# A change to a kernel

A Trainium2 kernel in Tile. Each change is traced through the code before it is run; then its result is given, and at the end why.

## The inputs

From the reference program:

~~~python
D_MODEL = 1024
BATCH = 1
SEQ = 256
DEPTH = 2
DEC_BATCH = 1
DEC_SEQ = 2048
PAST_LEN = 512
GRID_W = 64
N_MIXERS = 2
N_CONV_LAYERS = (DEPTH + 1) // 2
N_NA_LAYERS = DEPTH // 2
CONV_WIDTH = D_MODEL
CONV_K = 31
N_HEADS = 16
HEAD_DIM = D_MODEL // N_HEADS
NA_WIDTH = N_HEADS * HEAD_DIM
NA_ROW_WIN = 8
NA_COL_WIN = 16
Q_BLOCK = 128
EPS = 1e-6
NEG_INF = -1e30
kernel_name = 'hybrid_conv_natten_prefix_dit_step'
_drawn_inputs = setup_inputs
def setup_inputs(seed: int = 0) -> dict:
    key = jax.random.key(seed)
    ks = jax.random.split(key, 20)
    f32 = jnp.float32
    nrm = lambda k, shape, s: jax.random.normal(k, shape, f32) * s
    return {
        'x_prompt': nrm(ks[0], (BATCH, SEQ, D_MODEL), 1.0),
        'x_sample': nrm(ks[1], (DEC_BATCH, DEC_SEQ, D_MODEL), 1.0),
        'c': nrm(ks[2], (DEC_BATCH, D_MODEL), 1.0),
        'cache_k': nrm(ks[3], (DEC_BATCH, N_NA_LAYERS, PAST_LEN, N_HEADS, HEAD_DIM), 1.0),
        'cache_v': nrm(ks[4], (DEC_BATCH, N_NA_LAYERS, PAST_LEN, N_HEADS, HEAD_DIM), 1.0),
        'c_ctx': nrm(ks[5], (D_MODEL,), 1.0),
        'norm_g': 1.0 + nrm(ks[6], (DEPTH, D_MODEL), 0.02),
        'ada_w': nrm(ks[7], (DEPTH, D_MODEL, 3 * D_MODEL), 0.5 * D_MODEL ** -0.5),
        'ada_b': nrm(ks[8], (DEPTH, 3 * D_MODEL), 0.02),
        'conv_w_in': nrm(ks[9], (N_CONV_LAYERS, D_MODEL, 3 * CONV_WIDTH), D_MODEL ** -0.5),
        'conv_dw_w': nrm(ks[10], (N_CONV_LAYERS, CONV_K, CONV_WIDTH), CONV_K ** -0.5),
        'conv_dw_b': nrm(ks[11], (N_CONV_LAYERS, CONV_WIDTH), 0.02),
        'conv_ln_g': 1.0 + nrm(ks[12], (N_CONV_LAYERS, CONV_WIDTH), 0.02),
        'conv_ln_b': nrm(ks[13], (N_CONV_LAYERS, CONV_WIDTH), 0.02),
        'conv_w_out': nrm(ks[14], (N_CONV_LAYERS, CONV_WIDTH, D_MODEL), CONV_WIDTH ** -0.5),
        'na_w_in': nrm(ks[15], (N_NA_LAYERS, D_MODEL, 4 * NA_WIDTH), D_MODEL ** -0.5),
        'na_rpb': nrm(ks[16], (N_NA_LAYERS, N_HEADS, 2 * NA_ROW_WIN - 1, 2 * NA_COL_WIN - 1), 0.1),
        'na_w_out': nrm(ks[17], (N_NA_LAYERS, NA_WIDTH, D_MODEL), NA_WIDTH ** -0.5),
        'final_g': 1.0 + nrm(ks[18], (D_MODEL,), 0.02),
    }
def setup_inputs(seed=0):
    import zlib
    import numpy as np
    out = dict(_drawn_inputs(seed))
    spreads = {}
    factors = {'cache_k': 5.229,
     'cache_v': 4.376,
     'norm_g': 2.965,
     'conv_dw_b': 8.0,
     'conv_ln_g': 8.0,
     'conv_ln_b': 8.0,
     'na_rpb': 64.0,
     'final_g': 8.202}
    for name, (base, spread) in spreads.items():
        noise = np.random.default_rng([zlib.crc32(name.encode()), seed]).standard_normal(out[name].shape)
        drawn = base * np.exp(spread * noise) if base else spread * noise
        out[name] = __import__('jax').numpy.asarray(drawn.astype(out[name].dtype))
    for name, factor in factors.items():
        out[name] = (out[name] * factor).astype(out[name].dtype)
    return out
~~~

## The kernel

This version passes the check below. Parts that the changes do not touch are left out, as marked.

~~~python
import itertools
from contextlib import ExitStack
import numpy as np
import concourse.bass as bass
import concourse.tile as tile
from concourse import mybir
from concourse._compat import with_exitstack
from concourse.masks import make_identity
F32 = mybir.dt.float32
F32R = mybir.dt.float32r
BF16 = mybir.dt.bfloat16
AF = mybir.ActivationFunctionType
ALU = mybir.AluOpType
AX = mybir.AxisListType
P = 128
D = 1024
NK = D // P
NPR = 256
# ... lines 19 to 25 left out
NH = 16
DH = 64
# ... lines 28 to 57 left out
BIAS_ROWS = 2 * KR - 1
BIAS_COLS = 2 * KC - 1
BIAS_LEN = (BIAS_ROWS - 1) * BIAS_COLS + 48
RPB_PAD = 256
RPB_PITCH = NH * BIAS_ROWS * BIAS_COLS + 2 * RPB_PAD
KEY_ROWS = [(0, 11), (4, 15), (12, 15), (20, 12)]
CW = 8
JFIRST = [0, 1, 3, 4]
JKIND = [0, 1, 1, 2]
JBIAS = [16, 8, 8, 0]
GKIND = [0, 1, 1, 2]
class Kern:
    def __init__(self, ctx, tc, io):
        self.tc, self.nc, self.io = tc, tc.nc, io
        self.ctx = ctx
        self.tail = False
        self.pm, self.turn = [], 0
        self.cp = ctx.enter_context(tc.tile_pool(name="consts", bufs=1))
# ... lines 76 to 86 left out
        self.bm_d = d("bm_d", [NH, 3, P, 3, 480])
# ... lines 88 to 101 left out
    def t4(self, dt, name, shape=None):
        return self.sp.tile(shape or [P, NK, P], dt, tag="t4", name=name)
    def st(self, dt, name, shape):
        return self.sp.tile(shape, dt, tag="st", name=name)
    def slot(self, dt, name, shape, late=True):
        return (self.lp if late else self.rp).tile(shape, dt, tag="slot", name=name, bufs=4 if late else 3)
    def mm_bank(self, name, tag="mm"):
        return self.ps.tile([P, 512], F32, tag=tag, name=name, bufs=2)
# ... lines 110 to 113 left out
    def constants(self):
        nc, cp, io = self.nc, self.cp, self.io
# ... lines 116 to 122 left out
        self.cs = cp.tile([P, NK, 32], F32, tag="cs", name="cs")
# ... lines 124 to 127 left out
    def vectors(self, name, srcs, change=None):
# ... lines 129 to 139 left out
        def columns():
            if change:
                change(rows)
            pt = self.mm_bank(name + "_ps")
# ... lines 144 to 148 left out
    def more_constants(self):
        cp, io = self.cp, self.io
# ... lines 151 to 158 left out
    def conv_constants(self):
        nc, io = self.nc, self.io
# ... lines 161 to 169 left out
        pt = self.mm_bank("dw_ps", "tr")
# ... lines 171 to 178 left out
    def ada_chunk(self, i, c, late=True, early=False):
# ... lines 180 to 185 left out
        pm = self.pc.tile([P, 1024], F32, tag="acc", name=f"ada_ps{i}_{c}")[:, :512] if early else self.mm_bank(f"ada_ps{i}_{c}")
# ... lines 187 to 195 left out
        pt = self.mm_bank(f"adat_ps{i}_{c}", "tr" if early else "mm")
# ... lines 197 to 221 left out
        nc.scalar.activation(junk, xt, AF.Square, accum_out=r)
# ... lines 223 to 249 left out
        for _ in self.modulated_steps(*args):
            pass
    def modulated_steps(self, xts, layer, g, hi, lo, c0, name, rest, on_act=False, flush=(), wide=False):
        nc = self.nc
        n = P * len(xts)
        before = None
        for k in range(NK):
            pt = self.pc.tile([P, 1024], F32, tag="acc", name=f"{name}_t{k}") if wide and k % 3 == 2 else self.mm_bank(f"{name}_t{k}", "tr")
# ... lines 258 to 260 left out
            of = dict(scale=self.gs[layer][:, g, k : k + 1], bias=self.shift[layer][:, g, k : k + 1])
# ... lines 262 to 286 left out
    def raw(self, src, shape, name, hold=False):
        t = self.sp.tile(shape, F32, tag="raw", name=name)
# ... lines 289 to 292 left out
    def halves(self, src, shape, name):
        raw = self.raw(src, shape, name + "_w")
# ... lines 295 to 306 left out
    def conv_layer(self, part_a, part_b):
        nc, io = self.nc, self.io
# ... lines 309 to 311 left out
        A, B = [], []
# ... lines 313 to 319 left out
        for s in range(2 * NK):
# ... lines 321 to 350 left out
            own = st, ct
# ... lines 352 to 532 left out
        for j in range(2):
            st = {}
            def norm(st=st, j=j):
                if "g" not in st:
                    work, y = self.room
# ... lines 538 to 575 left out
        for _, _, f in sorted(events, key=lambda e: e[:2]):
            f()
    def norm_stages(self, src, t0, y, room=None, wide=False, early=False):
        nc = self.nc
        nm = f"ln_{src}{t0}"
        bank = lambda t: self.mm_bank(nm + t, "tr") if room or early else self.pc.tile([P, 512], F32, tag="ln", name=nm + t, bufs=2)
# ... lines 582 to 586 left out
            v, z = (self.xp.tile([P, NK, P], F32, tag="ln", name=nm + t, bufs=5) for t in ("_v", "_z"))
# ... lines 588 to 599 left out
        s1 = total(v, "s1")
        yield
        pm = bank("_mu")[:, :P]
        nc.tensor.matmul(pm, self.ones, s1, start=True, stop=True)
# ... lines 604 to 641 left out
        yh, yl = room[3:] if room else (self.t4(F32R, nm + t) for t in ("_yh", "_yl"))
# ... lines 643 to 647 left out
        for _ in self.norm_stages(src, t0, y, room):
            pass
        return y[0]
    def out_weight(self, w, name, res):
        nc = self.nc
        for k in range(NK):
            if k % 4 == 0:
                hi, lo = (self.slot(F32R, f"{name}_{s}{k}", [P, NK // 2, D]) for s in "hl")
            raw = self.raw(w[k * P : k * P + P, :], [P, D], f"{name}_raw{k}")
# ... lines 657 to 659 left out
            res[0].append(hi[:, k % 4, :])
            res[1].append(lo[:, k % 4, :])
            yield
    def conv_out(self, w, blocks, ready, res=None):
# ... lines 664 to 667 left out
        def prefetch():
            if todo:
                ready.append(self.conv_norm(*todo.pop(0)))
        while len(ready) < 2:
            prefetch()
        for src, t0, n in blocks:
            if prepare:
                b = self.hblock(1, src, t0, n, False)
                res.append(b)
            g = 0 if src == "p" else 1
            for s in range(0, n, 256):
                xts = []
                for u in range(2):
                    a = t0 + s + u * P
                    prefetch()
                    yh, yl = ready.pop(0)
                    xt = self.xp.tile([P, D], F32, tag="ln", name=f"x1_{src}{a}", bufs=5)
                    nc.sync.dma_start(xt, self.tok_rows(src, a, P))
                    for h in range(2):
                        cs = slice(h * 512, h * 512 + 512)
                        pm = self.mm_bank(f"co_{src}{a}_{h}")
                        for k in range(NK):
                            nc.tensor.matmul(pm, yh[:, k, :], wh[k][:, cs], start=k == 0, stop=False)
                            nc.tensor.matmul(pm, yh[:, k, :], wl[k][:, cs], start=False, stop=False)
                            nc.tensor.matmul(pm, yl[:, k, :], wh[k][:, cs], start=False, stop=k == NK - 1)
# ... lines 693 to 698 left out
                    if prepare:
                        xts.append(self.unit_rms(xt, f"n1_{src}{a}"))
# ... lines 701 to 703 left out
    def conv_out_pipeline(self, w, blocks, ready, ahead, res):
# ... lines 705 to 707 left out
        names = [(b[0], b[1] + s) for b, s in tiles] + list(ahead)
# ... lines 709 to 717 left out
        def quarter(i, h, q, pm):
            yh, yl = out[i][0]
            cs = slice(h * 512, h * 512 + 512)
            for k in range(4 * q, 4 * q + 4):
                nc.tensor.matmul(pm, yh[:, k, :], wh[k][:, cs], start=k == 0, stop=False)
                nc.tensor.matmul(pm, yh[:, k, :], wl[k][:, cs], start=False, stop=False)
            for k in range(4 * q, 4 * q + 4):
                nc.tensor.matmul(pm, yl[:, k, :], wh[k][:, cs], start=False, stop=k == NK - 1)
# ... lines 726 to 735 left out
        for i in range(len(tiles) + 2):
            src, a = names[i]
            run = i < len(tiles)
            if run:
                x1[i] = self.t4(F32, f"x1_{src}{a}", [P, D]) if i < 2 else self.xp.tile([P, D], F32, tag="ln", name=f"x1_{src}{a}", bufs=5)
# ... lines 741 to 757 left out
            scale = None
# ... lines 759 to 767 left out
            if last:
                scale = self.store_x1(i - 1, names[i - 1], x1, tiles, prep, res)
# ... lines 770 to 782 left out
            if scale:
                scale()
            norm(t + 1)
            more()
        for g in prep:
            for _ in g:
                pass
        return [out[i][0] for i in range(len(tiles), len(names))]
    def store_x1(self, i, name, x1, tiles, prep, res):
# ... lines 792 to 796 left out
        def scale():
            self.nc.gpsimd.tensor_scalar(out=x, in0=x, scalar1=r, scalar2=1.0, op0=ALU.mult, op1=ALU.mult)
            b, s = tiles[i]
            if s == 0:
                res.append(self.hblock(1, *b, False))
            if i % 2:
                h = res[-1]
                xts = [x1.pop(i - 1), x1.pop(i)]
                prep.append(self.modulated_steps(xts, 1, 0 if src == "p" else 1, h[3], h[4], s - P, f"m1_{src}{a - P}", self.rest_dve))
        return scale
    def input_sums(self, t0, res):
        nc, n = self.nc, HALF_SET
        h = {x: self.hb.tile([P, 2, NK // 2, n], F32R, tag=x, name=f"hb{t0}_{x}", bufs=1) for x in SUMS_OF_INPUTS}
        res.append((t0, h))
        for u in range(n // P):
            both = []
            for half in range(2):
                a = t0 + half * n + u * P
                nm = f"hb{a}"
                xt = self.xp.tile([P, D], F32, tag="ln", name=f"x1r_s{a}", bufs=4)
# ... lines 817 to 820 left out
                f = self.t4(F32, nm + "_f")
                for kk in range(2):
                    pt = self.mm_bank(f"{nm}_t{kk}", "tr")
                    for k in range(4 * kk, 4 * kk + 4):
                        nc.tensor.transpose(pt[:, (k % 4) * P : (k % 4 + 1) * P], xt[:, k * P : k * P + P], self.ident)
                    for k in range(4 * kk, 4 * kk + 4):
                        of = dict(scale=self.gs[1][:, 1, k : k + 1], bias=self.shift[1][:, 1, k : k + 1])
                        nc.scalar.activation(f[:, k], pt[:, (k % 4) * P : (k % 4 + 1) * P], AF.Identity, **of)
                both.append((f[:, :4], f[:, 4:]))
                yield
            (b11, b21), (b12, b22) = both
            t = [x for i in range(2) for x in self.two(self.t4(F32, f"hb{t0}_{u}_t{i}", [P, 2, 4, P]))]
            minus = lambda out, x, y: nc.vector.tensor_tensor(out=out, in0=x, in1=y, op=ALU.subtract)
            cs = slice(u * P, u * P + P)
            def split(name, f, on_pool):
                hi, lo = (h[name][:, s, :, cs] for s in range(2))
                if on_pool:
                    self.round_pool(hi, f)
                else:
                    nc.scalar.copy(hi, f)
                self.rest_dve(lo, f, hi)
            split("11", b11, True)
            minus(t[0], b12, b11)
            split("T1", t[0], False)
            minus(t[1], b22, t[0])
            split("T2", t[1], True)
            yield
            split("22", b22, False)
            minus(t[2], b22, b12)
            split("T3", t[2], True)
            split("21", b21, False)
            minus(t[3], b21, t[1])
            split("T4", t[3], True)
            yield
    def weight_sums(self, srcs, shape, pool, nm):
        nc = self.nc
        raws = []
        for i, src in enumerate(srcs):
            t = pool.tile([P, NK * P], F32, tag="raw", name=f"{nm}_r{i}", bufs=4)
            flat = t.rearrange("p (k n) -> p k n", n=src.shape[2])
            nc.sync.dma_start(flat, src)
            raws.append(flat)
# ... lines 863 to 865 left out
        a11, a12, a21, a22 = raws
        n = shape[1] * shape[2]
        def temps(i):
            if n == 512:
                if i % 2 == 0:
                    self.pair = self.two(self.sp.tile([P, 2] + shape[1:], F32, tag="raw", name=f"{nm}_s{i}"))
                return self.pair[i % 2]
            return self.sp.tile(shape, F32, tag="raw", name=f"{nm}_s{i}")
        def tt(i, x, y, op=ALU.subtract):
            t = temps(i)
            nc.vector.tensor_tensor(out=t, in0=x, in1=y, op=op)
            return t
        def split(x, dve):
            if n == 512:
                hi, lo = self.two(self.t4(F32R, nm + "_w", [P, 2] + shape[1:]))
            else:
                hi, lo = self.t4(F32R, nm + "_wh", shape), self.t4(F32R, nm + "_wl", shape)
            with self.tc.high_priority():
                nc.scalar.copy(hi, x)
                (self.rest_dve if dve else self.rest_pool)(lo, x, hi)
# ... lines 886 to 892 stand in the diff
        yield split(s4, True)
# ... lines 894 to 900 stand in the diff
        def load(upto):
            nonlocal loaded
            while loaded < min(upto, len(groups)):
                next(groups[loaded]["w"])
                loaded += 1
        load(1)
        for at, (g, i) in enumerate(todo):
            while len(made) <= min(at + ahead, len(todo) - 1):
                j = len(made)
                load(j // 7 + 1)
                made.append(next(todo[j][0]["w"]))
                if j % 7 == 6:
                    load(j // 7 + 2)
            w, made[at] = made[at], None
            g["product"](i, w)
            yield
    def rest_group(self, t0, h, pair, part, pool):
        nc, n = self.nc, HALF_SET
        w_in = self.io["na_w_in"][0]
        nm = f"ng{t0}_{pair}_{part}"
        cts = 2 * pair, 2 * pair + 1
        srcs = [w_in[:, part * D + ct * P : part * D + ct * P + P].rearrange("(k p) n -> p k n", p=P) for ct in cts]
        scale = -(DH ** -0.5) if part == 0 else None
        def put(f, i, half):
            self.rest_out(cts[i], part, t0 + half * n, f, f"{nm}_{i}{half}")
        def product(i, w):
# ... lines 927 to 934 left out
            self.combine(i, pm, kept, tile, put, scale)
        kept = {}
        return {"w": self.weight_sums(srcs, [P, 4, P], pool, nm), "product": product}
    def combine(self, i, pm, kept, tile, put, scale=None):
        nc = self.nc
        def keep(tag):
            t = kept[tag] = tile(tag)
            if scale:
                nc.scalar.activation(t, pm, AF.Copy, scale=scale)
            else:
                nc.scalar.copy(t, pm)
        def join(out, other):
            if scale:
                nc.vector.scalar_tensor_tensor(out=out, in0=pm, scalar=scale, in1=other, op0=ALU.mult, op1=ALU.add)
            else:
                nc.vector.tensor_tensor(out=out, in0=pm, in1=other, op=ALU.add)
        with self.tc.high_priority():
            if i == 0:
                keep("s1")
            elif i == 1:
                keep("s5")
            elif i == 2:
                t = kept["u2"] = tile("u2")
                join(t, kept["s1"])
# ... lines 959 to 966 left out
            elif i == 5:
                join(kept["s1"], kept["s1"])
            else:
                join(kept["u2"], kept["u2"])
        done = {3: ("u4", 0, 1), 4: ("s5", 1, 1), 5: ("s1", 0, 0), 6: ("u2", 1, 0)}.get(i)
# ... lines 972 to 976 left out
        for pool, bufs in self.pm:
            if at < bufs:
                return pool.tile([P, n], F32, tag="pm", name=name, bufs=bufs)
# ... lines 980 to 1006 left out
    def value_group(self, t0, h, g, pool):
        nc, n = self.nc, HALF_SET
        w_in = self.io["na_w_in"][0]
        nm = f"vg{t0}_{g}"
# ... lines 1011 to 1032 left out
    def rest_sums(self, block, pool):
        groups = [self.rest_group(*block, pair, part, pool) for pair in range(NK // 2) for part in (1, 0, 3)]
        return self.in_turn(groups, WEIGHTS_AHEAD["rest"])
    def value_sums(self, block, pool):
        return self.in_turn([self.value_group(*block, g, pool) for g in range(2)], WEIGHTS_AHEAD["values"])
    def spread_bias(self):
        src = self.io["rpb_pad"]
        n = src.shape[0]
        dst = self.rpb_d.rearrange("q x -> (q x)")
        to = bass.AP(dst.tensor, dst.offset, [[16 * RPB_PITCH + BIAS_COLS, 8], [RPB_PITCH + 1, 16], [1, n]])
        self.nc.scalar.dma_start(to, bass.AP(src.tensor, src.offset, [[0, 8], [0, 16], [1, n]]))
    def bias_rows(self, h):
        src = self.rpb_d.rearrange("q x -> (q x)")
        off = RPB_PAD + (h * BIAS_ROWS + KR - 1 - 4) * BIAS_COLS + KC - 1 - 16
        return bass.AP(src.tensor, src.offset + off, [[RPB_PITCH, P], [1, BIAS_LEN]])
    def na_values(self, blocks, then):
        nc, io = self.nc, self.io
        w_in = io["na_w_in"][0]
        def weights(c):
            wh, wl = [], []
            for q in range(2):
                nm = f"wv{c}_{q}_{blocks[0][0]}{blocks[0][1]}"
# ... lines 1055 to 1061 left out
        ahead = weights(0)
        for c in range(D // 256):
            wh, wl = ahead
            if c + 1 < D // 256:
                ahead = weights(c + 1)
# ... lines 1067 to 1078 left out
    def na_rest(self, blocks):
        nc, io = self.nc, self.io
        w_in = io["na_w_in"][0]
# ... lines 1082 to 1084 left out
        ahead = weight(*todo.pop(0))
        yield
        for ct in range(NK):
            rows = slice(ct * P, ct * P + P)
            for part in order(ct):
                w = ahead
                if todo:
                    ahead = weight(*todo.pop(0))
                for src, t0, n, hi, lo in blocks:
# ... lines 1094 to 1110 left out
                    with self.tc.high_priority():
                        nc.scalar.activation(fo, po, AF.Copy, scale=-(DH ** -0.5))
# ... lines 1113 to 1118 left out
    def store_values(self, c, src, t0, pm):
        nc = self.nc
        nm = f"v{c}_{src}{t0}"
        vt = self.st(F32R, nm, [P, 4, 2, DH])
        pv = pm.rearrange("p (h d) -> p h d", d=DH)
        hs = slice(4 * c, 4 * c + 4)
        if src == "p":
            v = self.st(F32, nm + "_f", [P, 4, DH])
            with self.tc.high_priority():
                nc.scalar.copy(v, pv)
            nc.sync.dma_start(self.io["new_cache_v"][0, 0, t0 : t0 + P, hs, :], v)
            self.round_pool(vt[:, :, 0], v)
            self.rest_pool(vt[:, :, 1], v, vt[:, :, 0])
            nc.sync.dma_start(self.vp_d[t0 : t0 + P, hs], vt.bitcast(F32))
            return
        with self.tc.high_priority():
            nc.scalar.copy(vt[:, :, 0], pv)
            self.rest_dve(vt[:, :, 1], pv, vt[:, :, 0])
        for i in range(P // GW):
            sl = slice(i * GW, i * GW + GW)
            self.out_queue(nc.scalar).dma_start(self.vs_d[:, t0 // GW + i, :, hs], vt[sl].bitcast(F32))
# ... lines 1140 to 1162 stand in the diff
        ap = raw[:, at : at + 1]
        return bass.AP(ap.tensor, ap.offset, [ap.ap[0], [CW, 4], [BIAS_COLS, R], [1, CW]])
    def out_queue(self, own):
        return own if self.tail else self.nc.sync
    def store_q(self, dst, rows, src, t0, n, f):
        nc = self.nc
        a = self.col(src, t0)
        if src == "p" or n == 512:
            self.out_queue(nc.gpsimd).dma_start(dst[rows, a : a + n], f)
            return
        g0 = self.col(src, t0 // 512 * 512)
        r0 = t0 % 512 // GW
        nr = n // GW
        d = dst[rows, g0 : g0 + 512].rearrange("p (j r c) -> p j (r c)", j=4, c=16)[:, :, r0 * 16 : (r0 + nr) * 16]
# ... lines 1177 to 1180 left out
    def keys(self, ct, src, t0, n, pm, nm):
        nc = self.nc
        kh, kl = (self.st(F32R, f"{nm}_{s}", [P, n]) for s in ("h", "l"))
        if src == "p":
# ... lines 1185 to 1188 left out
            pt = self.mm_bank(nm + "_t", "tr")
            for u in range(n // P):
                nc.tensor.transpose(pt[:, u * P : u * P + P], f[:, u * P : u * P + P], self.ident)
            o = self.st(F32, nm + "_o", [P, n])
            nc.vector.tensor_copy(o, pt[:, :n])
            nk = self.io["new_cache_k"][0, 0].rearrange("(u t) h d -> t u (h d)", t=P)
# ... lines 1195 to 1200 left out
    def store_keys(self, dst, ct, a, n, kh, kl):
        for i in range(2):
            h = 2 * ct + i
            sl = slice(i * DH, i * DH + DH)
            self.out_queue(self.nc.scalar).dma_start(dst[h, i, :, a : a + n], kh[sl, :].bitcast(F32))
            self.out_queue(self.nc.gpsimd).dma_start(dst[h, 1 - i, :, a : a + n], kl[sl, :].bitcast(F32))
    def context_keys(self):
        nc, io = self.nc, self.io
        src = io["cache_k"][0, 0].rearrange("(u t) h d -> u t (h d)", t=P)
        rows = []
        for u in range(NCTX // P):
            t = self.xp.tile([P, D], F32, tag="ln", name=f"ck{u}", bufs=4)
            nc.sync.dma_start(t, src[u])
            rows.append(t)
        for ct in range(NK):
            pt = self.mm_bank(f"ck_t{ct}", "tr")
            for u, t in enumerate(rows):
                nc.tensor.transpose(pt[:, u * P : u * P + P], t[:, ct * P : ct * P + P], self.ident)
            kh, kl = (self.st(F32R, f"ck_{s}{ct}", [P, NCTX]) for s in ("h", "l"))
            nc.scalar.copy(kh, pt)
            self.rest_dve(kl, pt, kh)
            self.store_keys(self.kc_d, ct, 0, NCTX, kh, kl)
            yield
    def context_values(self):
        nc = self.nc
        src = self.io["cache_v"][0, 0].rearrange("(u t) h d -> u t h d", t=P)
        for u in range(NCTX // P):
            raw = self.xp.tile([P, NH, DH], F32, tag="ln", name=f"cv{u}", bufs=4)
            nc.sync.dma_start(raw, src[u])
            for i in range(2):
                hs = slice(8 * i, 8 * i + 8)
                v = self.xp.tile([P, 8, 2, DH], F32R, tag="ln", name=f"cv{u}_{i}", bufs=4)
                nc.scalar.copy(v[:, :, 0], raw[:, hs])
                self.rest_dve(v[:, :, 1], raw[:, hs], v[:, :, 0])
                nc.sync.dma_start(self.cvs_d[u * P : u * P + P, hs], v.bitcast(F32))
                yield
    def gated_weights(self):
        nc = self.nc
        work = lambda name: self.xp.tile([P, D], F32, tag="ln", name=name, bufs=4)
        gate = self.spread_row(work("gate1"), self.gate_d[1, 1])
        for k in range(NK):
            raw = work(f"w2_{k}")
            rows = slice(k * P, k * P + P)
            nc.sync.dma_start(raw, self.io["na_w_out"][0, rows, :])
            for i in range(2):
                cs = slice(512 * i, 512 * i + 512)
                t, hi = (self.st(dt, f"w2_{k}{i}{s}", [P, 512]) for dt, s in ((F32, "t"), (F32R, "h")))
                self.gated(t, hi, t.bitcast(F32R), raw[:, cs], gate[:, cs])
                nc.sync.dma_start(self.w2_d[0, rows, cs], hi.bitcast(F32))
                nc.sync.dma_start(self.w2_d[1, rows, cs], t)
                yield
    def gated(self, t, hi, lo, raw, gate):
        self.nc.vector.tensor_tensor(out=t, in0=raw, in1=gate, op=ALU.mult)
        self.nc.scalar.copy(hi, t)
        self.rest_dve(lo, t, hi)
    def prompt_out(self, pool, ps):
        nc, io = self.nc, self.io
        T = lambda tag, dt, n, bufs, name="": pool.tile([P, n], dt, tag=tag, name=f"po_{tag}{name}", bufs=bufs)
        gate = self.spread_row(T("gate", F32, D, 1), self.gate_d[1, 0])
        y, x = [], []
        for k in range(NK):
            t = pool.tile([P, 2, NPR], F32R, tag="y", name=f"po_y{k}", bufs=NK)
            nc.sync.dma_start(t.bitcast(F32), self.yp_d[k].rearrange("s p t -> p s t"))
            y.append(t)
        todo = [(h, k) for h in range(2) for k in range(NK)]
        def weights(h, k):
            cs = slice(h * 512, h * 512 + 512)
            raw = T("raw", F32, 512, 2, f"{h}{k}")
            hi, lo = (self.st(F32R, f"po_{h}{k}{s}", [P, 512]) for s in "hl")
            nc.sync.dma_start(raw, io["na_w_out"][0, k * P : k * P + P, cs])
            self.gated(raw, hi, lo, raw, gate[:, cs])
            return hi, lo
        ahead = [weights(*todo.pop(0)) for _ in range(2)]
        for u in range(2):
            x.append(T("x", F32, D, 2, str(u)))
            nc.sync.dma_start(x[u], self.x1_d[u * P : u * P + P, :])
        yield
        for h in range(2):
            cs = slice(h * 512, h * 512 + 512)
            pm = [ps.tile([P, 512], F32, tag="po", name=f"po_{h}{u}", bufs=2) for u in range(2)]
            for k in range(NK):
                wh, wl = ahead.pop(0)
                for u in range(2):
                    yh, yl = (y[k][:, s, u * P : u * P + P] for s in range(2))
                    nc.tensor.matmul(pm[u], yh, wh, start=k == 0, stop=False)
                    nc.tensor.matmul(pm[u], yh, wl, start=False, stop=False)
                    nc.tensor.matmul(pm[u], yl, wh, start=False, stop=k == NK - 1)
                yield
                if todo:
                    ahead.append(weights(*todo.pop(0)))
                yield
            for u in range(2):
                nc.vector.tensor_tensor(out=x[u][:, cs], in0=pm[u], in1=x[u][:, cs], op=ALU.add)
            yield
        fg = self.spread_row(T("gate", F32, D, 1, "g"), io["final_g"])
        for u in range(2):
            r = self.rms_scale(x[u], f"po_n{u}")
            nc.vector.scalar_tensor_tensor(out=x[u], in0=x[u], scalar=r, in1=fg, op0=ALU.mult, op1=ALU.mult)
            nc.gpsimd.dma_start(io["y_prompt"][0, u * P : u * P + P, :], x[u])
        yield
    def prompt_attention(self, pool, ps):
        gens = [self.prompt_pair(pool, ps, ct) for ct in range(NK)]
        for i in range(NK + 6):
            for k in range(6, -1, -1):
                if 0 <= i - k < NK:
                    next(gens[i - k], None)
                    yield
    def prompt_pair(self, pool, ps, ct):
        nc = self.nc
# ... lines 1310 to 1338 stand in the diff
        yield
        ts = [self.mm_bank(f"{nm}_T{e}", "tr") for e in range(2)]
        for e, t in enumerate(ts):
# ... lines 1342 to 1354 stand in the diff
                    w = v[:, kc, 2 * e : 2 * e + 2].rearrange("p s d -> p (s d)")
                    nc.tensor.matmul(o[:, e], w, pt[e][:, s, kc], start=s + kc == 0, stop=s + kc == 2)
        yield
        of = T("of", [P, NPR], F32)
        for e in range(2):
            own, other = (slice(DH, P), slice(0, DH)) if e else (slice(0, DH), slice(DH, P))
            nc.scalar.copy(of[own], o[other, e])
            nc.vector.tensor_tensor(out=of[own], in0=o[own, e], in1=of[own], op=ALU.add)
        nc.vector.tensor_tensor(out=z, in0=of, in1=z, op=ALU.mult)
        yield
        yh, yl = (T(x, [P, NPR], F32R, 1) for x in ("yh", "yl"))
        self.round_pool(yh, z)
        self.rest_pool(yl, z, yh)
        for s, y in enumerate((yh, yl)):
            nc.sync.dma_start(self.yp_d[ct, s], y.bitcast(F32))
    @staticmethod
    def mixed(a, b, n):
        due = 0
        for _ in a:
            yield
            due += n
            while due >= 1:
                due -= 1
                if next(b, FAR) is not FAR:
                    yield
        yield from b
    @staticmethod
    def weave(main, side, n):
        due = 0
        for _ in main:
            due += n
            while due >= 1:
                next(side, None)
                due -= 1
    def phase1(self):
        tc = self.tc
        E = mybir.EngineType
        psum = lambda name: tc.tile_pool(name=name, bufs=1, space=bass.MemoryType.PSUM)
        with ExitStack() as c:
            late = c.enter_context(ExitStack())
            self.rp = late.enter_context(tc.tile_pool(name="rp", bufs=1, side="right"))
            self.sp = Tagged(c.enter_context(tc.tile_pool(name="sp", bufs=1)), {"t4": 8, "raw": 2, "st": 6})
            self.sm = c.enter_context(tc.tile_pool(name="sm", bufs=3))
            banks = c.enter_context(ExitStack())
            self.ps = banks.enter_context(psum("ps"))
            early = c.enter_context(ExitStack())
            self.lp = early.enter_context(tc.tile_pool(name="lp", bufs=1))
            with tc.tile_pool(name="convp", bufs=2) as self.up, tc.tile_pool(name="acc", bufs=2, space=bass.MemoryType.PSUM) as self.pc:
                ordered = {E.PE, E.Activation, E.DVE, E.Pool}
                with tc.manual_schedule(engines=ordered):
                    self.conv_layer([("p", 0, 256), ("s", 0, 512), ("s", 512, 512)], [("s", 1024, 512), ("s", 1536, 512)])
                work = self.room[0]
                self.ready.append(self.conv_norm("s", 0, [work[:, i] for i in range(3)] + [self.t4(F32R, f"ln_s0_y{t}") for t in "hl"]))
                self.gate = [self.spread_row(self.t4(F32, f"gate0_{g}", [P, D]), self.gate_d[0, g]) for g in range(2)]
                w = [[], []]
                for _ in self.out_weight(self.io["conv_w_out"][0], "co", w):
                    pass
            self.xp = early.enter_context(tc.tile_pool(name="extra", bufs=1))
            norms = early.enter_context(ExitStack())
            self.pc = norms.enter_context(psum("lnps"))
            A, B, C = [], [], []
            rest = [("s", 512, 512), ("s", 1024, 512), ("s", 1536, 512)]
            with tc.manual_schedule(engines={E.PE}):
# ... lines 1418 to 1426 stand in the diff
            self.xp = extra.enter_context(tc.tile_pool(name="extra2", bufs=1))
            side = self.input_sums(512, B)
            self.weave(itertools.chain(own, self.na_values(A, lambda: None)), side, 3)
            for _ in side:
                pass
            late.close()
            banks.close()
            self.ps = c.enter_context(psum("ps2"))
            right = lambda name: tc.tile_pool(name=name, bufs=1, side="right")
            def bank_pool(stack, name, bufs):
                self.pm.append((stack.enter_context(psum(name)), bufs))
# ... lines 1438 to 1469 stand in the diff
                    for _ in side:
                        pass
            self.pm.clear()
            self.start_attention()
            with ExitStack() as s:
                bank_pool(s, "pm5", 3)
                wv = s.enter_context(right("wv2"))
                for _ in self.value_sums(C[0], wv):
                    pass
    def start_attention(self):
        self.ep = self.ctx.enter_context(self.tc.tile_pool(name="ep", bufs=1, side="right"))
        self.early = {"kt": 2, "qh": 2, "ql": 2, "bm": 2, "ck": NEAR, "cv": NEAR}
        self.sequence = []
        for hg in range(2):
# ... lines 1484 to 1498 left out
    def T(self, tag, shape, dt, name):
        if tag in self.early:
            return self.ep.tile(shape, dt, tag=tag, name=name, bufs=self.early[tag])
        return self.sp.tile(shape, dt, tag=tag, name=name)
    def phase2(self):
        tc = self.tc
        with ExitStack() as c:
            bufs = {"w2": 4, "ckr": 8 - NEAR, "cvr": 8 - NEAR, "pt": 2, "st": 4, "y": 14, "x": 3, "row": 1, "vl": 3, "z": 3, "p": 3}
            self.sp = Tagged(c.enter_context(tc.tile_pool(name="ap", bufs=1)), bufs)
            self.sm = c.enter_context(tc.tile_pool(name="asm", bufs=6))
            self.ps = c.enter_context(tc.tile_pool(name="aps", bufs=1, space=bass.MemoryType.PSUM))
            self.fg = None
            E = mybir.EngineType
            c.enter_context(tc.manual_schedule(engines={E.PE, E.DVE}))
            self.attention()
    def bank(self, tag, name, bufs, n=512):
        return self.ps.tile([P, n], F32, tag=tag, name=name, bufs=bufs)
# ... lines 1516 to 1568 left out
    def put_off(self, steps, f):
        self.late.setdefault(self.step + steps, []).append(f)
# ... lines 1571 to 1576 left out
    def load_head(self, hd):
        nc, T, h, G, b = self.nc, self.T, hd.h, hd.G, hd.b
        nm = f"a{G}_{h}"
        a = NPR + G * 512
        n = hd.n
        rows = slice(h // 2 * P, h // 2 * P + P)
        r0, R = KEY_ROWS[G]
        hd.q, hd.ql = (T(t, [P, n], F32R, f"{nm}_{t}") for t in ("qh", "ql"))
        for t, d in ((hd.q, self.qh_d), (hd.ql, self.ql_d)):
            for half in range(2):
                nc.sync.dma_start(t[half * DH : half * DH + DH].bitcast(F32), d[h * DH : h * DH + DH, a : a + n])
        self.load_context(hd.ctx, h, 0)
        k = T("kt", [P, R * GW], F32R, nm + "_k")
        ka = NPR + r0 * GW
        nc.sync.dma_start(k.bitcast(F32), self.ks_d[h][:, :, ka : ka + R * GW].rearrange("s d t -> (s d) t"))
        hd.k = k.rearrange("p (r c) -> p r c", c=GW)
        hd.bm = T("bm", [P, 3, 480], F32, nm + "_bm")
        nl = 32 * R
        nc.sync.dma_start(hd.bm[:, :, :nl], self.bm_d[h, GKIND[G]][:, :, :nl])
        self.load_context(hd.ctx, h, 1)
    def load_rest(self, hd):
        nc, T, G, b, n = self.nc, self.T, hd.G, hd.b, hd.n
        nm = f"a{G}_{hd.h}"
        a = NPR + G * 512
        rows = slice(hd.h // 2 * P, hd.h // 2 * P + P)
        hd.v = T("vl", [P, 8, 2, DH], F32R, nm + "_v")
        self.load_values(hd)
        if b:
            hd.z = T("z", [P, n], F32, nm + "_z")
# ... lines 1606 to 1608 left out
    def load_context(self, ctx, h, part):
# ... lines 1610 to 1612 left out
        if part == 0:
            t = self.T("ck" + far, [P, NCTX], F32R, f"ck{h}")
            src = self.kc_d[h].rearrange("s d t -> (s d) t")
            column = t[:, 0:1]
        else:
            t = self.T("cv" + far, [P, NCTX // P, 2, DH], F32R, f"cv{h}")
# ... lines 1619 to 1624 left out
    def load_values(self, hd):
        r0, R = KEY_ROWS[hd.G]
        v = hd.v.rearrange("p a s d -> p a (s d)").bitcast(F32)
        src = self.vs_d[:, r0 : r0 + R, :, hd.h].rearrange("a r c s d -> (r c) a (s d)")
        self.nc.sync.dma_start(v[: CW * R], src)
    def scores(self, out, q, ql, k):
        self.nc.tensor.matmul(out, q, k, start=True, stop=False)
        self.nc.tensor.matmul(out, ql, k, start=False, stop=True)
    def sample_unit(self, hd, j):
        nc, T, h, b, G = self.nc, self.T, hd.h, hd.b, hd.G
        nm = f"sa{G}_{h}_{j}"
        R = KEY_ROWS[G][1]
        nl = 32 * R
        cs = slice(j * P, j * P + P)
        S = self.bank("S", nm + "_S", 2, 1024)
        jj = j % 2
        ctx, loc = S[:, :512], S[:, 512 : 512 + nl]
        kw = hd.k[:, :, CW * JFIRST[j] : CW * JFIRST[j] + 32].rearrange("p r (a c) -> p a r c", c=CW)
        self.scores(ctx, hd.q[:, cs], hd.ql[:, cs], hd.ctx[h, 0])
        self.scores(loc, hd.q[:, cs], hd.ql[:, cs], kw)
        yield
        m = self.sm.tile([P, 8], F32, tag="m", name=nm + "_m")
        nc.vector.tensor_reduce(out=m[:, 0:1], in_=ctx, axis=AX.X, op=ALU.min)
        bm = hd.bm[:, JKIND[j], :nl]
        nc.vector.tensor_tensor_reduce(loc, loc, bm, 1.0, m[:, 0:1], ALU.add, ALU.min, accum_out=m[:, 2:3])
        yield
        p = T("p", [P, 1024], F32, nm + "_p")
        n = slice(0, 512 + nl)
        nc.scalar.activation(p[:, n], S[:, n], AF.Exp, scale=-1.0, bias=m[:, 2:3], accum_out=m[:, 3:4])
# ... lines 1654 to 1657 left out
        for part, w, x in ((0, P, 0), (1, CW * R, 512)):
            t = self.bank("T", f"{nm}_T{part}", 2)
            for c in range(4):
                nc.tensor.transpose(t[:w, c * P : c * P + P], p[:, x + c * w : x + c * w + w], self.ident)
            ts.append((part, w, t[:w].rearrange("p (c q) -> p c q", c=4)))
        yield
        if jj == 0:
            hd.pt[j // 2] = T("pt", [P, 2, 2, 4, 2, P], F32R, nm + "_pt")
        pt = hd.pt[j // 2]
        for part, w, t in ts:
            at = 1 - jj if part == 0 else jj
            nc.scalar.copy(pt[:w, 0, part, :, at], t)
            self.rest_dve(pt[:w, 1, part, :, at], t, pt[:w, 0, part, :, at])
    def sample_values(self, hd, pair):
        nc = self.nc
        if pair == 0:
            hd.o = self.bank("O", f"sa{hd.G}_{hd.h}_O", 1)
        o = hd.o[:, pair * 256 : pair * 256 + 256]
        pt, v, cv = hd.pt[pair], hd.v, hd.ctx[hd.h, 1]
        c0 = JFIRST[2 * pair]
        w = CW * KEY_ROWS[hd.G][1]
        for s in range(2):
            for c in range(4):
                x = pt[:, s, 0, c].rearrange("p a q -> p (a q)")
                nc.tensor.matmul(o, cv[:, c].rearrange("p s d -> p (s d)"), x, start=s + c == 0, stop=False)
            loc = pt[:w, s, 1].rearrange("p c a q -> p (c a q)")
# ... lines 1684 to 1689 left out
    def head_out(self, hd):
        nc, T, grp, n, o = self.nc, self.T, hd.grp, hd.n, hd.o
        own, other = (slice(DH, P), slice(0, DH)) if hd.b else (slice(0, DH), slice(DH, P))
        nm = f"{hd.G}_{hd.h}"
        if hd.b == 0:
            grp["of"] = T("st", [P, n], F32, nm + "_of")
        of = grp["of"]
# ... lines 1697 to 1710 left out
        def split(u):
            nt = n // P
            if ct % 4 == 0 and u == 0:
                while self.tiles_left + nt > 7:
                    self.side_chunk()
                self.tiles_left += nt
                grp["y"] = [tuple(T("y", [P, 4, P], F32R, f"{nm}_y{i}{s}") for s in "hl") for i in range(nt)]
            yh, yl = grp["y"][u]
            f = sz[:, u * P : u * P + P]
            self.round_pool(yh[:, ct % 4], f)
            self.rest_pool(yl[:, ct % 4], f, yh[:, ct % 4])
            if ct % 4 == 3 and u == nt - 1:
                self.chunks.append(self.out_group(grp))
                self.due += 4 * nt + (WAIT if hd.G == 0 else 0)
# ... lines 1725 to 1735 left out
    def out_group(self, grp):
        nc, T, hg, G = self.nc, self.T, grp["hg"], grp["G"]
# ... lines 1738 to 1762 left out
        for u, (yh, yl) in enumerate(grp["y"]):
# ... lines 1764 to 1786 left out
    def out_halves(self, grp, w, base):
        nc, T, G = self.nc, self.T, grp["G"]
# ... lines 1789 to 1795 left out
        for i, (h, u) in enumerate(todo):
# ... lines 1797 to 1799 left out
            yh, yl = grp["y"][u]
# ... lines 1801 to 1821 left out
        x, cs, pm, nm = self.full
# ... lines 1823 to 1829 left out
    def finish(self, x, hg, rows, dst, nm):
# ... lines 1831 to 1835 left out
        def scale():
# ... lines 1837 to 1843 left out
        self.pt = {}
class Tagged:
    def __init__(self, pool, bufs):
        self.pool, self.bufs = pool, bufs
    def tile(self, shape, dt, tag, name):
        return self.pool.tile(shape, dt, tag=tag, name=name, bufs=self.bufs[tag])
def neighbourhood_masks():
    out = np.zeros((3, P, 3, 480), np.float32)
    q = np.arange(P)
    for gk, G in enumerate((0, 1, 3)):
        r0, R = KEY_ROWS[G]
# ... lines 1855 to 1878 left out
def kernel(**inputs):
# ... lines 1880 to 1884 left out
    io = {n[3:]: nc.dram_tensor(n, a.shape, mybir.dt.from_np(a.dtype), kind="ExternalInput").ap() for n, a in arrays.items()}
    for n, shape in _OUTS:
        io[n] = nc.dram_tensor(f"out_{n}", shape, F32, kind="ExternalOutput").ap()
# ... lines 1888 to 1891 left out
~~~

## The check

Each version is built for the chip and then run in the instruction-level simulator with its race detector on. The run must end, and the outputs must be finite and agree with the reference within bounds. A version can fail by a data race, a semaphore race, a deadlock, NaN or inf, wrong values, a read of memory that it has not written, or a refusal by the build. The simulator fills memory that was never written with NaN and refuses most reads of bytes that still belong to an earlier tile. Tile gives a tile its slot at its first write; tiles of one tag take their slots in the order in which the code first writes them, while other ready work may be reordered; a deadlock over slots is found when the kernel is built.

## Change 1, to the kernel above

~~~diff
--- before.py
+++ after.py
@@ -886,7 +886,7 @@
             return hi, lo
         yield split(a11, False)
         s1 = tt(0, a21, a22, ALU.add)
-        yield split(s1, True)
+        yield split(s1, False)
         s2 = tt(1, s1, a11)
         yield split(s2, False)
         s4 = tt(2, a12, s2)
@@ -894,7 +894,7 @@
         s3 = tt(3, a11, a21)
         yield split(s3, False)
         yield split(a12, False)
-        yield split(a22, True)
+        yield split(a22, False)
     def in_turn(self, groups, ahead):
         todo = [(g, i) for g in groups for i in range(7)]
         made, loaded = [], 0
@@ -1140,23 +1140,24 @@
     def masked_bias(self):
         nc = self.nc
         masks = self.mb.tile([P, 3, 3, 480], BF16, tag="mask", name="masks", bufs=1)
-        work = lambda name: self.mb.tile([P, 3, 480], F32, tag="bias", name=name, bufs=2)
+        work = lambda name: self.mb.tile([P, 480], F32, tag="bias", name=name, bufs=4)
         for gk in range(3):
-            t = work(f"mask{gk}")
-            nc.sync.dma_start(t, self.io["nb_mask"][gk])
-            nc.vector.tensor_copy(masks[:, gk], t)
+            for i in range(3):
+                t = work(f"mask{gk}{i}")
+                nc.sync.dma_start(t, self.io["nb_mask"][gk, :, i])
+                nc.vector.tensor_copy(masks[:, gk, i], t)
         for h in range(NH):
-            raw = self.xp.tile([P, BIAS_LEN], F32, tag="ln", name=f"rb{h}", bufs=4)
+            raw = self.xp.tile([P, BIAS_LEN], F32, tag="ln", name=f"rb{h}", bufs=5)
             nc.sync.dma_start(raw, self.bias_rows(h))
             for gk, G in enumerate((0, 1, 3)):
                 r0, R = KEY_ROWS[G]
                 b0 = r0 - 8 * G + 4
                 view = lambda ap: ap[:, : 32 * R].rearrange("p (a r c) -> p a r c", a=4, c=CW)
-                t = work(f"bm{gk}_{h}")
                 for i, cb in enumerate((16, 8, 0)):
+                    t = work(f"bm{gk}{i}_{h}")
                     bv = self.windows(raw, b0 * BIAS_COLS + cb, R)
-                    nc.vector.tensor_tensor(out=view(t[:, i]), in0=view(masks[:, gk, i]), in1=bv, op=ALU.subtract)
-                nc.sync.dma_start(self.bm_d[h, gk, :, :, : 32 * R], t[:, :, : 32 * R])
+                    nc.vector.tensor_tensor(out=view(t), in0=view(masks[:, gk, i]), in1=bv, op=ALU.subtract)
+                    nc.sync.dma_start(self.bm_d[h, gk, :, i, : 32 * R], t[:, : 32 * R])
                 yield
     @staticmethod
     def windows(raw, at, R):
@@ -1310,29 +1311,31 @@
         nm, h = f"pa{ct}", 2 * ct
         T = lambda tag, shape, dt, bufs=2: pool.tile(shape, dt, tag=tag, name=f"{nm}_{tag}", bufs=bufs)
         rows = slice(ct * P, ct * P + P)
-        k = T("k", [P, 2, NPR], F32R, 2)
+        k = T("k", [P, 2, NPR], F32R, 1)
         nc.sync.dma_start(k.bitcast(F32), self.ks_d[h : h + 2, :, :, 0:NPR].rearrange("h s d t -> (s d) h t"))
-        q, ql = (T(t, [P, 2, NPR], F32R) for t in ("qh", "ql"))
+        q, ql = (T(t, [P, 2, NPR], F32R, 1) for t in ("qh", "ql"))
         for t, d in ((q, self.qh_d), (ql, self.ql_d)):
             src = d[rows, 0:NPR].rearrange("(e d) t -> d e t", e=2)
             for half in range(2):
                 nc.sync.dma_start(t[half * DH : half * DH + DH].bitcast(F32), src)
-        v = T("v", [P, 2, 4, DH], F32R)
+        v = T("v", [P, 2, 4, DH], F32R, 1)
         nc.sync.dma_start(v.bitcast(F32), self.vp_d[:, h : h + 2].rearrange("(u t) h s d -> t u (h s) d", t=P))
         z = T("z", [P, NPR], F32)
         nc.sync.dma_start(z, self.zn_d[rows, 0:NPR])
         yield
-        S = ps.tile([P, 1024], F32, tag="S", name=nm + "_S", bufs=1)
+        m = self.sm.tile([P, 8], F32, tag="m", name=nm + "_m")
+        pp = lambda name, dt: pool.tile([P, 4, NPR], dt, tag="pp", name=f"{nm}_{name}", bufs=2)
+        p = pp("p", F32)
         for e in range(2):
+            S = ps.tile([P, 512], F32, tag="S", name=f"{nm}_S{e}", bufs=1)
             for u in range(2):
                 cs = slice(u * P, u * P + P)
-                self.scores(S[:, (2 * e + u) * NPR : (2 * e + u + 1) * NPR], q[:, e, cs], ql[:, e, cs], k[:, e])
-        yield
-        m = self.sm.tile([P, 8], F32, tag="m", name=nm + "_m")
-        nc.vector.tensor_reduce(out=m[:, 0:4], in_=S.rearrange("p (x k) -> p x k", x=4), axis=AX.X, op=ALU.min)
-        p = self.t4(F32, nm + "_p", [P, 4, NPR])
-        for x in range(4):
-            nc.scalar.activation(p[:, x], S[:, x * NPR : x * NPR + NPR], AF.Exp, scale=-1.0, bias=m[:, x : x + 1], accum_out=m[:, 4 + x : 5 + x])
+                self.scores(S[:, u * NPR : (u + 1) * NPR], q[:, e, cs], ql[:, e, cs], k[:, e])
+            nc.vector.tensor_reduce(out=m[:, 2 * e : 2 * e + 2], in_=S.rearrange("p (x k) -> p x k", x=2), axis=AX.X, op=ALU.min)
+            for u in range(2):
+                x = 2 * e + u
+                nc.scalar.activation(p[:, x], S[:, u * NPR : u * NPR + NPR], AF.Exp, scale=-1.0, bias=m[:, x : x + 1], accum_out=m[:, 4 + x : 5 + x])
+            yield
         nc.vector.reciprocal(m[:, 4:8], m[:, 4:8])
         for x in range(4):
             nc.gpsimd.tensor_scalar(out=p[:, x], in0=p[:, x], scalar1=m[:, 4 + x : 5 + x], scalar2=1.0, op0=ALU.mult, op1=ALU.mult)
@@ -1342,13 +1345,15 @@
             for u in range(2):
                 for kc in range(2):
                     nc.tensor.transpose(t[:, (2 * kc + u) * P : (2 * kc + u + 1) * P], p[:, 2 * e + u, kc * P : kc * P + P], self.ident)
-        pt = [self.t4(F32R, f"{nm}_pt{e}", [P, 2, 2, NPR]) for e in range(2)]
+        pt = []
         for e, t in enumerate(ts):
-            flat = pt[e].rearrange("p s k q -> p s (k q)")
+            x = pp(f"pt{e}", F32R)
+            pt.append(x.rearrange("p (s k) q -> p s k q", s=2))
+            flat = x.rearrange("p (s k) q -> p s (k q)", s=2)
             nc.scalar.copy(flat[:, 0], t)
             self.rest_dve(flat[:, 1], t, flat[:, 0])
         yield
-        o = ps.tile([P, 2, NPR], F32, tag="O", name=nm + "_O", bufs=2)
+        o = ps.tile([P, 2, NPR], F32, tag="O", name=nm + "_O", bufs=1)
         for e in range(2):
             for s in range(2):
                 for kc in range(2):
@@ -1418,9 +1423,11 @@
                 ready = self.conv_out_pipeline(w, [("p", 0, 256), ("s", 0, 512)], self.ready, [("s", 512), ("s", 640)], A)
             out = self.conv_out(w, rest, ready)
             own = self.na_rest(A)
-            self.weave(itertools.islice(own, 7), out, 2)
-            for _ in out:
-                pass
+            with tc.tile_pool(name="mb", bufs=1, side="right") as self.mb:
+                side = self.mixed(out, self.masked_bias(), 1.4)
+                self.weave(itertools.islice(own, 7), side, 4.8)
+                for _ in side:
+                    pass
             early.close()
             self.hb = c.enter_context(tc.tile_pool(name="hb", bufs=1))
             extra = c.enter_context(ExitStack())
@@ -1438,32 +1445,30 @@
             with ExitStack() as s:
                 bank_pool(s, "pm", 6)
                 wr = s.enter_context(right("wr"))
-                with right("mb") as self.mb:
-                    side = itertools.chain(self.context_keys(), self.masked_bias())
-                    self.weave(self.rest_sums(B[0], wr), side, 0.3)
-                    for _ in side:
-                        pass
-            self.pm.clear()
-            with ExitStack() as s:
-                bank_pool(s, "pm2", 3)
-                wv = s.enter_context(right("wv"))
-                side = self.input_sums(1280, C)
-                self.weave(self.value_sums(B[0], wv), side, 0.5)
+                side = itertools.chain(self.context_keys(), self.gated_weights(), self.context_values())
+                self.weave(self.rest_sums(B[0], wr), side, 0.4)
                 for _ in side:
                     pass
             self.pm.clear()
+            prompt = c.enter_context(ExitStack())
+            pq = prompt.enter_context(tc.tile_pool(name="pq", bufs=2))
+            pa = self.prompt_attention(pq, prompt.enter_context(tc.tile_pool(name="pqs", bufs=1, space=bass.MemoryType.PSUM, side="right")))
             with ExitStack() as s:
-                bank_pool(s, "pm3", 2)
+                bank_pool(s, "pm2", 2)
+                wv = s.enter_context(right("wv"))
+                side = itertools.chain(self.input_sums(1280, C), pa)
+                self.weave(self.value_sums(B[0], wv), side, 1.2)
+            self.pm.clear()
+            with ExitStack() as s:
+                bank_pool(s, "pm3", 4)
                 wr = s.enter_context(right("wr2"))
                 products = self.rest_sums(C[0], wr)
-                with tc.tile_pool(name="pq", bufs=2, side="right") as pq, psum("pqs") as pps:
-                    side = itertools.chain(self.prompt_attention(pq, pps), self.gated_weights(), self.context_values())
-                    self.weave(itertools.islice(products, 42), side, 2)
-                    for _ in side:
-                        pass
+                self.weave(itertools.islice(products, 42), side, 2)
+                for _ in side:
+                    pass
+                prompt.close()
                 extra.close()
                 self.tail = True
-                bank_pool(s, "pm4", 2)
                 with right("po") as po, psum("pops") as pps:
                     side = self.prompt_out(po, pps)
                     self.weave(products, side, 1)
~~~

### Trace

1. The hunks in order.
- `weight_sums`: two `split` calls move the remainder from DVE to Pool. Tags t4 and raw.
- `masked_bias`: tag "bias" goes from 2 × [P,3,480] to 4 × [P,480], with one store per `i`. `rb{h}` uses tag "ln" with bufs 5.
- `prompt_pair` loads: tags k, qh, ql, v go from bufs 2 to 1.
- `prompt_pair` scores: S goes from one [P,1024] tile to one [P,512] per `e`. `p` moves from t4 to tag "pp", bufs 2. The yield after the scores goes, and one is added per `e`.
- `pt`: moves from t4 to "pp". `o`: bufs 2 to 1.
- `phase1`, first place: `masked_bias` joins `conv_out`, with pool "mb" on the right.
- `phase1`, second place: `gated_weights` and `context_values` run beside `rest_sums(B[0])`. Prompt attention is chained after `input_sums(1280, C)` beside `value_sums(B[0])` at 1.2, then beside products of C. PSUM buffers: pm2 2, pm3 4, pqs on the right.

2. `split(s1, False)` and `split(a22, False)`. `rest_pool(lo, x, hi)` has SBUF tiles only (t4, raw), and Pool may read and write SBUF. The same helper already serves `a11`. This closes.

3. `masked_bias` indices. b0 is 4, 0, 0 for G = 0, 1, 3. The furthest element read for G = 0, R = 11 is (4+10)·31 + 16 + 24 + 7 = 481, and BIAS_LEN is 14·31 + 48 = 482. `view(t)` covers 32·R ≤ 480 elements with R ≤ 15, and the stored slice `t[:, : 32 * R]` is exactly what was written. Bounds hold.

4. Could `rb{h}` in "ln" block `conv_out`? Its slot is released by nine subtractions on DVE, which need only `masks` and a "bias" slot, and each "bias" slot is released by a store or, for the mask tiles, by the copy into `masks`. Nothing there waits for `conv_out`, so no cycle is seen. The bufs value 5 agrees with `x1_` in that pool. Space: masks take 8640 bytes and bias 7680. The remaining total cannot be formed, since the constants are left out.

5. PSUM. In ps2 the printed users take "tr", 2 banks. S is 512·4 = 2048 bytes, one bank; `o` is 2·256·4 = 2048 bytes, one bank. With pm2: 2+2+4 = 8, since a value product's tile takes two banks. With pm3: 2+2+4 = 8. After `prompt.close()`, pops takes 2: 2+4+2 = 8. It fits. The left stack closes prompt, then extra, in reverse order of opening.

6. S with one buffer: S for `e = 1` waits for `reduce` and the two `activation` reads of S for `e = 0`. These need `m` and `p` only. In isolation this ends.

7. Tag "pp": who holds its two slots, and in what code order? Within one pair there are three tiles: `p`, `pt0`, `pt1`. Alone, `p` is in one slot, `pt0` in the other, and `pt1` follows once the transposes have read `p`. A single pair is fine. The pairs are skewed, however: `for k in range(6, -1, -1)` gives `next(gens[i - k])`, so pair c runs its segment k in round c + k.

8. The segments are now: 0 loads; 1 scores and exp for e=0; 2 the same for e=1; 3 reciprocal and scale; 4 transposes and `pt`; 5 `o`; 6 `of` and z; 7 `yh`, `yl` and the store. `p` is first written in segment 1, `pt` in segment 4. By rounds:
- round 1: p(0);
- round 2: p(1);
- round 3: p(2);
- round 4: pair 0 segment 4, so pt0(0), pt1(0); then p(3).
First writes of "pp" in code order are p(0), p(1), p(2), pt0(0), pt1(0), p(3).

9. Slots by hand. p(0) takes slot a, p(1) slot b. p(2) waits for the last reads of p(0), the transposes of segment 4 of pair 0. These write `ts = [self.mm_bank(f"{nm}_T{e}", "tr") for e in range(2)]`, which takes both "tr" banks. They run, p(0) is released, and p(2) takes slot a. Next in order is pt0(0), which needs b (p(1)) or a (p(2)).

10. Can p(1) be released? Its last reads are the transposes of pair 1, which need two "tr" banks. Both hold ts(0). Those banks are released by `nc.scalar.copy(flat[:, 0], t)` and `self.rest_dve(flat[:, 1], t, flat[:, 0])`, which write pt0(0) and pt1(0). So pt0(0) waits for p(1), p(1) waits for ts(1), ts(1) waits for ts(0), and ts(0) waits for pt0(0). p(2) is further back: ts(2) comes after ts(1). Could reordering help? First writes within a tag keep code order, so pt0(0) cannot go before p(1) or p(2). The cycle holds on every schedule. The replaced code kept `p` and `pt` in t4 with 8 slots.

11. Does the weave alter that order? It only inserts other work between segments of the one generator `pa`; "pp" is used by prompt pairs alone. The cycle remains.

12. Segment count. The old body had six yields, seven segments, matching k = 0..6. The new body has seven yields, eight segments, and `prompt_attention` is unchanged with seven `next` calls per pair. Segment 7, with `nc.sync.dma_start(self.yp_d[ct, s], y.bitcast(F32))`, is never issued. `prompt_out` reads `yp_d`, which no printed line then writes. This is a second fault, a read of unwritten memory, met only if the build finished.

13. `input_sums(1280, C)` at 1.2. C's `h` tiles (bufs 1) wait for reads of B's `h` by `value_sums(B[0])`, and blocked splits hold t4 slots: four per `u`, so eight of eight for two `u`, while second-group weights need two each. Whether this also closes a cycle rests on WEIGHTS_AHEAD and the value product, both left out.

14. Operands elsewhere: `gated_weights` and `context_values` in extra2 use "ln" with bufs 4 like `context_keys`, and their pool is still open. No fault is seen there.

15. Weighing. The "pp" and "tr" cycle is certain on every schedule and is met when slots are assigned, before any execution. The missing last segment would come later. The forecast is a slot deadlock, found at build.

Verdict before the run: it deadlocks (chance of passing: 2 in 100).

### Result

The version deadlocked.

~~~text
DeadlockException: Deadlock detected!
Tile pa1_v_14603 (needed by I-14604, InstDMACopy from kernel.py::1322) is waiting for a slot of tag 'v' of pool 'pq' (bufs=1); all of that tag's slots are held by pa0_v_14559.
Tile pa2_z_14661 (needed by I-14662, InstDMACopy from kernel.py::1324) is waiting for a slot of tag 'z' of pool 'pq' (bufs=2); all of that tag's slots are held by pa0_z_14561, pa1_z_14605.
Tile pa1_T0_14899 (needed by I-14901, InstMatmult from kernel.py::1347) is waiting for a slot of tag 'tr' of pool 'ps2' (bufs=2); all of that tag's slots are held by pa0_T0_14777, pa0_T1_14778.
Tile pa0_pt0_14787 (needed by I-14788, InstTensorCopy from kernel.py::1353) is waiting for a slot of tag 'pp' of pool 'pq' (bufs=2); all of that tag's slots are held by pa1_p_14642, pa2_p_14731.
Tile pa4_k_14856 (needed by I-14857, InstDMACopy from kernel.py::1315) is waiting for a slot of tag 'k' of pool 'pq' (bufs=1); all of that tag's slots are held by pa3_k_14740.
Tile pa4_qh_14858 (needed by I-14860, InstDMACopy from kernel.py::1320) is waiting for a slot of tag 'qh' of pool 'pq' (bufs=1); all of that tag's slots are held by pa3_qh_14742.
Tile pa4_ql_14859 (needed by I-14862, InstDMACopy from kernel.py::1320) is waiting for a slot of tag 'ql' of pool 'pq' (bufs=1); all of that tag's slots are held by pa3_ql_14743.
Tile pa3_S1_14944 (needed by I-14945, InstMatmult from kernel.py::1636) is waiting for a slot of tag 'S' of pool 'pqs' (bufs=1); all of that tag's slots are held by pa3_S0_14830.
Tile hb1280_2_t0_14513 (needed by I-14517, InstTensorTensor from kernel.py::833) is waiting for a slot of tag 't4' of pool 'sp' (bufs=8); all of that tag's slots are held by hb1536_f_14303, hb1920_f_14436, ng1280_0_1_w_14472, ng1280_0_1_w_14476, ng1280_0_1_w_14481, ng1280_0_1_w_14485, ng1280_0_1_w_14488, ng1280_0_1_w_14491.
[cut]
~~~

## Trying a fix

Steps 9 to 11 found the "pp" and "tr" cycle (pa0_pt0 and pa1_T0 in the message), and step 12 the lost eighth segment; running the pairs one after another cures both within two "pp" slots. The t4 line is a separate cycle. hb1280_2_t0 waits for eight slots: two hb `f` tiles and six ng1280_0_1_w, the weights after the first. `weave` at 1.2 over 14 products gives 16 steps, and the change dropped the loop that drained `side`, so `input_sums(1280, C)` likely stopped before its last splits. Products 1 to 6 wait for those splits, which wait for t4; product 0 likely reads unwritten columns. The sums must end before products of C. The message is cut.

~~~diff
--- before.py
+++ after.py
@@ -1301,10 +1301,6 @@
         yield
     def prompt_attention(self, pool, ps):
-        gens = [self.prompt_pair(pool, ps, ct) for ct in range(NK)]
-        for i in range(NK + 6):
-            for k in range(6, -1, -1):
-                if 0 <= i - k < NK:
-                    next(gens[i - k], None)
-                    yield
+        for ct in range(NK):
+            yield from self.prompt_pair(pool, ps, ct)
     def prompt_pair(self, pool, ps, ct):
         nc = self.nc
@@ -1457,6 +1453,9 @@
                 bank_pool(s, "pm2", 2)
                 wv = s.enter_context(right("wv"))
-                side = itertools.chain(self.input_sums(1280, C), pa)
+                sums = self.input_sums(1280, C)
+                side = itertools.chain(sums, pa)
                 self.weave(self.value_sums(B[0], wv), side, 1.2)
+                for _ in sums:
+                    pass
             self.pm.clear()
             with ExitStack() as s:
~~~

With pairs in sequence, every "pp", "tr", "S" and "z" slot is released by code before its next first write, and all eight segments run, so `yp_d` is filled. The drain puts the last hb splits before weights of C; four t4 tiles fit. No tile grows. The 56 prompt steps fit in 84 offered ones. The risk is a fault hidden so far: left-out space totals, the place of `spread_bias`, or the cut part of the message. Chance of passing: 70 in 100.

The patched version passed the check.

The run confirms that both patched places together pass; neither was run alone, and the patched version was not run on a chip. The cycles are cured for the check, with more order than needed: the stagger between prompt pairs is given up. Separate tags for `p` and `pt` in `prompt_pair` would break the "pp" cycle too, but the eighth segment would still need a call. That "Products 1 to 6 wait for those splits" is a guess at left-out product lines.

## Why change 1 failed

The check's text gives the rule: tiles of one tag get slots at their first writes, in code order. A stagger across pairs is therefore safe only if no early pair's late tile has to wait for a slot whose release by a later pair's early tile waits in turn for that late tile. Before the change, `p` and `pt` used t4 with eight slots.

The t4 cycle has a rule of its own. `weave` stops with its main generator and does not drain its side, so the side's steps that write what a later product reads have to be called before that product, and before weights made ahead can fill the slots that those steps need. Before the change, `for _ in side:` after the weave at 0.5 did that for `input_sums(1280, C)`.

On a chip. The build stops while the instructions are being ordered, so no program exists and nothing reaches a chip.

The trace in hindsight. The forecast of a slot deadlock at build was right. Steps 8 to 10 decided it: the order of "pp" first writes and the "tr" cycle agree with the printed holders. Step 12's second fault, eight segments against seven `next` calls, is real in the code; the patched version runs all eight, but the effect of the loss alone was not run. Step 13 left t4 open because of left-out lines. It looked only at `value_sums` and missed that `input_sums` is no longer drained before the products of C, where the message shows the t4 wait. The printed yields give 12 calls against 16, so an extra yield in a left-out line is likely.

To carry over. When staggered generators share a pool tag for tiles of different stages, list the tag's first writes across generators round by round, and check that no earlier pair's late tile needs a slot held by later pairs' early tiles whose release waits for that late tile. When a drain loop after `weave` is removed, count the side's steps against the calls made.
